# A change to a kernel

A Trainium2 kernel in Tile. Each change is traced through the code before it is run; then its result is given, and at the end why.

## The inputs

From the reference program:

~~~python
D_MODEL = 1024
BATCH = 1
SEQ = 1024
DEPTH = 2
DEC_BATCH = 8
DEC_SEQ = 8
PAST_LEN = 8192
PAGE_SIZE = 128
N_MIXERS = 2
N_HGRN = (DEPTH + 1) // 2
N_RWKV = DEPTH // 2
MIX_W = D_MODEL
HG_HEADS = 8
HG_DK = MIX_W // HG_HEADS
HG_DV = MIX_W // HG_HEADS
HG_CHUNK = 64
RW_N = 64
RW_HEADS = MIX_W // RW_N
RW_DECAY_LORA = 64
RW_ICL_LORA = 64
RW_VRES_LORA = 32
RW_LNX_EPS = 64e-5
MEM_LEN = 256
X_HEADS = 4
X_DH = 128
CROSS_W = X_HEADS * X_DH
BRANCH_W = MIX_W + CROSS_W
IN_COLS = 3 * MIX_W + CROSS_W + BRANCH_W
NORM_EPS = 1e-6
LOG_FLOOR = 1e-30
kernel_name = 'hgrn2_rwkv7_memxattn_decode_step'
F32 = jnp.float32
_first_inputs = setup_inputs
_narrow_inputs = setup_inputs
~~~

The reference program's inputs, by name, type and shape:

~~~text
x_prompt: float32 [1, 1024, 1024]
x_sample: float32 [8, 8, 1024]
mem_prompt: float32 [1, 256, 1024]
state_hgrn: float32 [1, 8, 8, 128, 128]
state_rwkv: float32 [1, 8, 16, 64, 64]
state_shift: float32 [1, 8, 1024]
cache_mem_k: float32 [2, 8, 256, 4, 128]
cache_mem_v: float32 [2, 8, 256, 4, 128]
norm_g: float32 [2, 1024]
w_in: float32 [2, 1024, 5120]
w_out: float32 [2, 1536, 1024]
mem_norm_g: float32 [2, 1024]
w_mem_kv: float32 [2, 1024, 1024]
hg_lb: float32 [1, 1024]
hg_onorm_g: float32 [1, 128]
rw_mu: float32 [1, 5, 1024]
rw_w0: float32 [1, 1024]
rw_w1: float32 [1, 1024, 64]
rw_w2: float32 [1, 64, 1024]
rw_a0: float32 [1, 1024]
rw_a1: float32 [1, 1024, 64]
rw_a2: float32 [1, 64, 1024]
rw_v0: float32 [0, 1024]
rw_v1: float32 [0, 1024, 32]
rw_v2: float32 [0, 32, 1024]
rw_kk: float32 [1, 1024]
rw_ka: float32 [1, 1024]
rw_rk: float32 [1, 16, 64]
rw_lnx_g: float32 [1, 1024]
rw_lnx_b: float32 [1, 1024]
final_g: float32 [1024]
~~~

## The kernel

This version passes the check below. Parts that the changes do not touch are left out, as marked.

~~~python
import math
from contextlib import ExitStack
import concourse.bass as bass
import concourse.tile as tile
from concourse import mybir
from concourse.masks import make_identity
from concourse._compat import with_exitstack
F32 = mybir.dt.float32
F32R = mybir.dt.float32r
I32 = mybir.dt.int32
AF = mybir.ActivationFunctionType
ALU = mybir.AluOpType
AX = mybir.AxisListType
PSUM = bass.MemoryType.PSUM
# ... lines 15 to 20 left out
T = TP + TS
KT = D // 128
NTT = 9
PCS = [(0, 384), (384, 384), (768, 320)]
# ... lines 25 to 36 left out
PLAN, PLAN2 = [[(x[0], int(x[1:])) for x in l.split()] for l in (
# ... lines 38 to 40 left out
ENG = dict(wm="gpsimd", um="gpsimd", vb="gpsimd", om="gpsimd", oa="gpsimd", bk0="gpsimd", bk1="vector", arA="gpsimd", arR="gpsimd", bx="vector", de="vector", ys="gpsimd", yr="vector", arC="gpsimd", sm="gpsimd", sa="vector", snm="vector", sna="vector", bkt="scalar", xm="scalar", ye="scalar")
# ... lines 42 to 69 left out
def setup(ctx, tc, g):
# ... lines 71 to 76 left out
    def open_psum(ng=3):
        g.psr.close()
        g.psg = g.psr.enter_context(tc.tile_pool(name="psg", bufs=ng, space=PSUM, reuse_waits="tile"))
        g.psm = g.psr.enter_context(tc.tile_pool(name="psm", bufs=8 - ng, space=PSUM, reuse_waits="tile"))
    g.open_psum = open_psum
    open_psum()
    g.sm = ctx.enter_context(tc.tile_pool(name="sm", bufs=6))
    c = g.cst
    g.ident = c.tile([128, 128], F32, name="ident")
    make_identity(nc, g.ident)
    g.mixT = g.dram.tile([BW, T], F32, name="mixT")
    g.brT = g.dram.tile([BW, T], F32, name="brT")
    g.x1 = g.dram.tile([T, D], F32, name="x1")
    g.vtk = g.dram.tile([T, D], F32, name="vtk0")
    g.kv1 = [g.dram.tile([128, XH, MEM], F32, name=f"kv1{j}") for j in range(2)]
    es = ExitStack()
    vp = es.enter_context(tc.tile_pool(name="vrp", bufs=1))
    vr = vp.tile([128, 128], F32, name="vrows")
    srcs = [g.norm_g.rearrange("a (k p) -> (a k) p", p=128),
            g.mem_norm_g.rearrange("a (k p) -> (a k) p", p=128),
            g.rw_mu.rearrange("o a (k p) -> (o a k) p", p=128),
            g.rw_w0.rearrange("a (k p) -> (a k) p", p=128),
            g.rw_a0.rearrange("a (k p) -> (a k) p", p=128),
            g.rw_kk.rearrange("a (k p) -> (a k) p", p=128),
            g.rw_ka.rearrange("a (k p) -> (a k) p", p=128),
            g.rw_rk.rearrange("a (k h) p -> (a k) (h p)", h=2),
            g.rw_lnx_g.rearrange("a (k p) -> (a k) p", p=128),
            g.rw_lnx_b.rearrange("a (k p) -> (a k) p", p=128)]
    names = ["ng", "mg", "mu", "w0", "a0", "kk", "ka", "rk", "lg", "lb"]
    r = 0
    g.vo = {}
    for nm, s in zip(names, srcs):
        n = s.shape[0]
        nc.sync.dma_start(out=vr[r:r + n, :], in_=s)
        g.vo[nm] = r
        r += n
    pv = g.psm.tile([128, 512], F32, name="pv", tag="m")
    nc.tensor.transpose(pv[:, :128], vr, g.ident)
    g.vec = c.tile([128, 128], F32, name="vec")
    nc.vector.tensor_copy(g.vec, pv[:, :128])
    sh = vp.tile([64, 128], F32, name="sh")
    nc.sync.dma_start(out=sh, in_=g.state_shift[0].rearrange("b (k p) -> (b k) p", p=128))
    pv = g.psm.tile([128, 64], F32, name="psh", tag="m")
    nc.tensor.transpose(pv, sh, g.ident[:64, :64])
    g.shT = c.tile([128, 64], F32, name="shT")
    nc.vector.tensor_copy(g.shT, pv)
    g.omu = c.tile([128, 48], F32, name="omu")
    nc.vector.tensor_scalar(g.omu, g.vec[:, g.vo["mu"]:g.vo["mu"] + 48], -1.0, 1.0, op0=ALU.mult, op1=ALU.add)
    es.close()
    g.onorm = c.tile([128, 1], F32, name="onorm")
    nc.gpsimd.dma_start(out=g.onorm, in_=g.hg_onorm_g.rearrange("a p -> p a"))
def pool(g, name, bufs, side="left"):
    return g.tc.tile_pool(name=name, bufs=bufs, side=side, reuse_waits="tile")
def sigmoid_ps(g, s, ps):
    nc = g.nc
    nc.vector.tensor_scalar(s, ps, -EXTOP, None, op0=ALU.max)
    nc.scalar.activation(s, s, AF.Exp, scale=-1.0)
    nc.scalar.activation(s, s, AF.Ln, bias=1.0)
    nc.scalar.activation(s, s, AF.Exp, scale=-1.0)
def vcol(g, nm, i):
    o = g.vo[nm] + i
    return g.vec[:, o:o + 1]
def rstd_of(g, ss, n, scale, eps, p=128, sm=None):
    nc = g.nc
    sm, w = (sm, 16) if sm else (g.sm, 9)
    v = sm.tile([128, w], F32, name="rv", tag="rv")
    nc.vector.tensor_scalar(v[:p, :n], ss, scale, eps, op0=ALU.mult, op1=ALU.add)
    y = sm.tile([128, w], F32, name="ry", tag="ry")
# ... lines 145 to 154 stand in the diff
    ss = g.sm.tile([128, 8], F32, name="ss", tag="ss")
    nc.scalar.activation(xs[:p], x[:p], AF.Square, accum_out=ss[:p, 0:1])
    r = rstd_of(g, ss[:p, 0:1], 1, 1.0 / D, EPS, p)
    nc.vector.tensor_scalar(xs[:p], x[:p], r, None, op0=ALU.mult)
def split(g, hi, lo, src, ehi="act", elo="pool"):
    nc = g.nc
    if ehi == "act":
        nc.scalar.activation(hi, src, AF.Copy)
    else:
        nc.vector.tensor_copy(hi, src)
    (nc.gpsimd if elo == "pool" else nc.vector).tensor_sub(lo, src, hi.bitcast(F32))
def load_w(g, pool, src, w, kt=KT, elo="pool", raws=2):
    nc = g.nc
    hi = pool.tile([128, kt, w], F32R, name="whi", tag="whi")
    lo = pool.tile([128, kt, w], F32R, name="wlo", tag="wlo")
    raw = pool.tile([128, kt, w], F32, name="wraw", tag="wraw", bufs=raws)
    nc.sync.dma_start(out=raw, in_=src.rearrange("(k p) c -> p k c", p=128))
    split(g, hi, lo, raw, elo=elo)
    return hi, lo
def mm3(g, out, ah, al, bh, bl, first, last):
    nc = g.nc
    nc.tensor.matmul(out, ah, bh, start=first, stop=False)
    nc.tensor.matmul(out, ah, bl, start=False, stop=False)
    nc.tensor.matmul(out, al, bh, start=False, stop=last)
def gemm_cm(g, w, xh, xl, pieces, evac, m=128, c0=0):
    wh, wl = w
    nk = wh.shape[1]
    for t0, n in pieces:
        ps = g.psg.tile([128, 512], F32, name="pg", tag="g")
        for k in range(nk):
            mm3(g, ps[:m, :n], wh[:, k, c0:c0 + m], wl[:, k, c0:c0 + m],
                xh(k)[:, t0:t0 + n], xl(k)[:, t0:t0 + n], k == 0, k == nk - 1)
        evac(ps[:m, :n], t0, n)
def gemm_ko(g, w, xh, xl, evac):
    nc = g.nc
    wh, wl = w
    nk = wh.shape[1]
    ps = [g.psg.tile([128, 512], F32, name="pg", tag="g") for _ in PCS]
    for k in range(nk):
        for a, x, first, last in ((wh, xh, k == 0, False), (wh, xl, False, False), (wl, xh, False, k == nk - 1)):
            for z, (t0, n) in zip(ps, PCS):
                nc.tensor.matmul(z[:, :n], a[:, k], x(k)[:, t0:t0 + n], start=first, stop=last)
    for z, (t0, n) in zip(ps, PCS):
        evac(z[:, :n], t0, n)
def build_hT(g, xsrc, layer, hi, lo, sp):
    nc = g.nc
    gb = g.vec[:, g.vo["ng"] + layer * KT:g.vo["ng"] + (layer + 1) * KT]
    for i in range(NTT):
        p = rows(i)
        x = sp.tile([128, D], F32, name="xin", tag="xin", bufs=4)
        nc.sync.dma_start(out=x[:p], in_=xsrc(i))
        xs = sp.tile([128, D], F32, name="xs", tag="xs", bufs=2)
        norm_rows(g, xs, x, p)
        h = sp.tile([128, KT, 128], F32, name="hf", tag="hf", bufs=2)
        for b in range(2):
            ps = g.psm.tile([128, 4, 128], F32, name="pt", tag="m")
            for j in range(4):
                k = 4 * b + j
                nc.tensor.transpose(ps[:, j, :p], xs[:p, 128 * k:128 * k + 128], g.ident[:p, :p])
            nc.vector.tensor_tensor(h[:, 4 * b:4 * b + 4, :p], ps[:, :, :p],
                                    gb[:, 4 * b:4 * b + 4, None].to_broadcast([128, 4, p]), op=ALU.mult)
        sl = (slice(None), slice(None), slice(128 * i, 128 * i + p))
        split(g, hi[sl], lo[sl], h[:, :, :p], elo="dve")
def memory_kv(g, mp, sp, kT0, v0):
    nc = g.nc
    xs = [sp("mxs")[:, :D] for _ in range(2)]
# ... lines 221 to 224 left out
    for layer in range(2):
# ... lines 226 to 228 left out
        for i in range(2):
            h = sp("mx")[:, :D].rearrange("p (k t) -> p k t", t=128)
            for b in range(2):
                ps = g.psm.tile([128, 4, 128], F32, name="pt", tag="m")
# ... lines 233 to 235 left out
                nc.vector.tensor_tensor(h[:, 4 * b:4 * b + 4], ps, gb[:, 4 * b:4 * b + 4, None].to_broadcast([128, 4, 128]),
                                        op=ALU.mult)
            sl = (slice(None), slice(None), slice(128 * i, 128 * i + 128))
            split(g, mh[sl], ml[sl], h)
# ... lines 240 to 251 left out
        for src, dst, out in ((kT, ko, g.o_ck), (vT, v, g.o_cv)):
            for i in range(2):
                ps = g.psm.tile([128, 4, 128], F32, name="pt", tag="m")
# ... lines 255 to 261 left out
def softmax_rows(g, pool, ps, nblk, layer, rowmask=None):
# ... lines 263 to 266 left out
    nm = g.sm.tile([128, 2], F32, name="nm", tag="nm")
    nc.vector.tensor_scalar(nm[:, :nblk], mx[:, :nblk], -QS, None, op0=ALU.mult)
    sm = g.sm.tile([128, 2], F32, name="smx", tag="smx")
    for b in range(nblk):
        nc.scalar.activation(P[:, b, :], ps[:, b, :], AF.Exp, bias=nm[:, b:b + 1], scale=QS,
                             accum_out=sm[:, b:b + 1])
    ri = g.sm.tile([128, 2], F32, name="ri", tag="ri")
    nc.vector.reciprocal(ri[:, :nblk], sm[:, :nblk])
    if rowmask is not None:
        nc.vector.tensor_mul(ri[:, :nblk], ri[:, :nblk], rowmask)
    for b in range(nblk):
        nc.vector.tensor_scalar(P[:, b, :], P[:, b, :], ri[:, b:b + 1], None, op0=ALU.mult)
# ... lines 279 to 281 left out
    ps = g.psx.tile([128, 2, MEM], F32, name="pxs", tag="x")
# ... lines 283 to 295 left out
class Cross:
    def __init__(self, g, layer, xh, xl, xk, xc, kT=None, v=None):
        self.g, self.layer, self.xh, self.xl, self.xk, self.xc = g, layer, xh, xl, xk, xc
        place = lambda t, nm: (t or xk.tile([128, 1024], F32, name=nm))[:, :1024]
# ... lines 300 to 315 left out
    def sample(self, bs, sp):
        g, nc, pool, layer = self.g, self.g.nc, self.xc, self.layer
        grp, bb, n = bs[0] // 4, bs[0] % 4, len(bs)
        ts = slice(32 * grp, 32 * grp + 32)
        ps = g.psx.tile([128, n, MEM], F32, name="pss", tag="x")
        vcs = []
        for x, b in enumerate(bs):
# ... lines 323 to 359 left out
def hgrn_masks(g, c):
    nc = g.nc
    si = c.tile([128, 32], I32, name="si")
    ti = c.tile([128, 32], I32, name="ti")
    xi = c.tile([128, 32], I32, name="xi")
    nc.gpsimd.iota(si, pattern=[[0, 32]], base=0, channel_multiplier=1)
    nc.gpsimd.iota(ti, pattern=[[1, 32]], base=0, channel_multiplier=0)
    nc.vector.tensor_scalar(si, si, 31, None, op0=ALU.bitwise_and)
# ... lines 368 to 373 left out
    base = c.tile([128, 32], F32, name="mbase")
    nc.vector.tensor_mul(base, a, u)
    lev = c.tile([128, 4, 32], I32, name="mlev")
    for n, h in enumerate((2, 4, 8, 16)):
# ... lines 378 to 381 left out
    return base, lev
def batch_masks(g):
    nc, c = g.nc, g.cst
    with pool(g, "bmt", 1) as tmp:
        pi, bi, t = (tmp.tile([128, 8], I32, name=nm) for nm in ("pi", "bi", "pq"))
        nc.gpsimd.iota(pi, pattern=[[0, 8]], base=0, channel_multiplier=1)
        nc.gpsimd.iota(bi, pattern=[[1, 8]], base=0, channel_multiplier=0)
        nc.vector.tensor_scalar(t, pi, 63, 3, op0=ALU.bitwise_and, op1=ALU.logical_shift_right)
        g.blk = c.tile([128, 8], F32, name="blk")
        nc.vector.tensor_tensor(g.blk, t, bi, op=ALU.is_equal)
        nc.vector.tensor_scalar(t, pi, 31, 3, op0=ALU.bitwise_and, op1=ALU.logical_shift_right)
        g.bmask = c.tile([128, 8], F32, name="bmask")
        nc.vector.tensor_tensor(g.bmask, t, bi, op=ALU.is_equal)
def hgrn_layer(ctx, g):
# ... lines 396 to 421 left out
    with pool(g, "xk", 1, "right") as xk:
        cr = Cross(g, 0, xh, xl, xk, None)
        with pool(g, "mem", 2, "right") as mp, pool(g, "ms", 8, "right") as ms:
            memory_kv(g, mp, lambda nm: slot(ms, nm), cr.kT, cr.v)
# ... lines 426 to 429 left out
        with pool(g, "hm", 1, "right") as hm, pool(g, "h2", 1, "right") as h2, pool(g, "xc", 1, "right") as xc, \
                pool(g, "hq", 1, "right") as hq, pool(g, "hs", BF["hs"], "right") as hs:
            cr.xc = xc
            hslot = lambda nm, b=0: hs.tile([128, 1024], F32, name=nm, tag="s")
# ... lines 434 to 438 left out
            def gate(j, ms):
# ... lines 440 to 444 left out
                def ev(ps, t0, n):
                    m, c = ms[t0 // 512], slice(t0 % 512, t0 % 512 + n)
# ... lines 447 to 489 left out
def slot(pool, nm):
    return pool.tile([128, T], F32, name=nm, tag="s")
def hgrn_head(g, hd, wp, xh, xl, h2, hq, mbase, mlev, att, atts, oT):
    nc = g.nc
    own = lambda nm, tag: hq.tile([128, HW[1]], F32, name=nm, tag=tag, bufs=BF[tag])
# ... lines 495 to 510 left out
    def ev_f(ps, t0, n):
        a, s = t0 // 512, slice(t0 % 512, t0 % 512 + n)
# ... lines 513 to 517 left out
        nc.vector.tensor_scalar(z, ps, -1.0, CAP, op0=ALU.mult, op1=ALU.min)
        nc.scalar.activation(l, l, AF.Exp, scale=-1.0)
        nc.scalar.activation(l, l, AF.Ln, bias=1.0)
# ... lines 521 to 525 left out
def hgrn_half(g, hd, half, h2, own, mbase, mlev, qk, zn, lt, vv, att, atts, oT, S):
    nc = g.nc
    N, nt = HW[half], 4
    mt = lambda nm, *shape, p=128: h2.tile([p, *shape], F32, name=nm, tag=nm, bufs=BF[nm])
    q, k, zn, lt = qk[:, :N], qk[:, QW:QW + N], zn[:, :N], lt[:, :N]
    f = own("f", "lt")[:, :N]
    nc.scalar.activation(f, lt, AF.Exp, scale=-1.0)
    kb = own("kb", "kb")[:, :N]
    nc.scalar.activation(kb[:, 1::2], zn[:, 1::2], AF.Exp)
    nc.vector.tensor_sub(zn, zn, lt)
    nc.scalar.activation(kb[:, 0::2], zn[:, 0::2], AF.Exp)
    nc.vector.tensor_mul(q[:, 1::2], q[:, 1::2], f[:, 1::2])
    nc.scalar.activation(k[:, 1::2], zn[:, 1::2], AF.Exp)
    cmp = mt("cmp", 5, 32)
    def diag_mms(lh, rh, sample):
        ps = g.ph["l"].tile([128, 5, 32], F32, name="plev", tag="m")
        for c in range(5 if sample else 4):
            for qd in range(4 if c < 4 else 2):
                o = 128 * c + 32 * qd
                nc.tensor.matmul(ps[32 * qd:32 * qd + 32, c, :], lh[:, o:o + 32], rh[:, o:o + 32],
                                 start=True, stop=True)
        return ps
    ps = diag_mms(kb, q, half)
    nc.vector.tensor_tensor(cmp[:, :4], ps[:, :4], mbase[:, None, :].to_broadcast([128, 4, 32]), op=ALU.mult)
    if half:
        nc.vector.tensor_tensor(cmp[:64, 4], ps[:64, 4], mbase[:64], op=ALU.mult)
# ... lines 552 to 558 left out
    nc.vector.tensor_tensor(two(q), two(q), two(f)[:, :, 0:1].to_broadcast([128, N // 2, 2]), op=ALU.mult)
    nc.vector.tensor_mul(k[:, 0::2], kb[:, 0::2], f[:, 1::2])
    def grow(h):
        n = N if h < LS else 512
        d, e = dec[h][:, :n // h], dec[2 * h][:, :n // (2 * h)]
        if h > 1:
# ... lines 565 to 567 left out
            nc.vector.tensor_tensor(v, v, w[:, :, :, None].to_broadcast([128, 2, n // (2 * h), h]), op=ALU.mult)
        nc.vector.tensor_mul(e, d[:, 0::2], d[:, 1::2])
    grow(1)
    for n, h in enumerate((2, 4, 8, 16)):
        ps = diag_mms(k, q, half and h < 8)
        nc.vector.copy_predicated(cmp[:, :4], mlev[:, n:n + 1, :].to_broadcast([128, 4, 32]), ps[:, :4])
# ... lines 574 to 576 left out
    for qd in range(4):
        s = slice(32 * qd, 32 * qd + 32)
# ... lines 579 to 581 left out
    ps = g.ph["l"].tile([128, 4, 32], F32, name="plev", tag="m")
# ... lines 583 to 587 left out
    for qd in (0, 2):
        s = slice(32 * qd, 32 * qd + 32)
        nc.scalar.activation(att[s, :, 32 * qd + 32:32 * qd + 64], ps[s], AF.Copy)
    grow(32)
    ps = g.ph["l"].tile([64, 4, 64], F32, name="plev", tag="m")
# ... lines 593 to 607 left out
    for c in range(4):
# ... lines 609 to 611 left out
        else:
            nc.vector.scalar_tensor_tensor(Sn, Ss[-1], eb[:, c:c + 1], pd[:, c, :], op0=ALU.mult, op1=ALU.add)
# ... lines 614 to 643 left out
    for j, s0 in enumerate(S0):
        vx = mt("vx", 4, 128, p=64)
        nc.vector.tensor_tensor(vx, vv[:64, 4:5].to_broadcast([64, 4, 128]),
                                g.blk[:64, 4 * j:4 * j + 4, None].to_broadcast([64, 4, 128]), op=ALU.mult)
        nc.vector.tensor_tensor(s0, s0, ebs[:, 4 * j:4 * j + 4, None].to_broadcast([128, 4, 128]), op=ALU.mult)
# ... lines 649 to 652 left out
def hgrn_norm_out(g, h2, po, n, p, dst):
    nc = g.nc
    sq = h2.tile([128, 4, 128], F32, name="sq", tag="sq", bufs=1)
    nc.scalar.activation(sq[:p, :n], po[:p, :n], AF.Square)
    ss = g.sm.tile([128, 8], F32, name="ss", tag="ss")
    nc.vector.tensor_reduce(ss[:p, :n], sq[:p, :n], axis=AX.X, op=ALU.add)
    r = rstd_of(g, ss[:p, :n], n, 1.0 / 128, EPS, p)
    on = h2.tile([128, 4, 128], F32, name="on", tag="on", bufs=1)
    nc.vector.tensor_tensor(on[:p, :n], po[:p, :n], r[:, :, None].to_broadcast([p, n, 128]), op=ALU.mult)
# ... lines 662 to 664 left out
    nc.scalar.activation(dst, pt.rearrange("p a b -> p (a b)"), AF.Copy, scale=g.onorm)
class NextNorm:
# ... lines 667 to 673 left out
    def __call__(self, i, p, x, xs):
# ... lines 675 to 677 left out
        for b in range(2):
            ps = g.psm.tile([128, 4, 128], F32, name="pt", tag="m")
# ... lines 680 to 683 left out
            if i < 8:
                nc.vector.tensor_tensor(Hp[:, 4 * b:4 * b + 4, 1 + 128 * i:129 + 128 * i], ps,
                                        gk.to_broadcast([128, 4, 128]), op=ALU.mult)
            else:
                for j in range(4):
                    nc.vector.tensor_scalar(Hs[:, 4 * b + j, :, 1:], ps[:, j, :64].rearrange("p (b s) -> p b s", s=LS),
                                            gb[:, 4 * b + j:4 * b + j + 1], None, op0=ALU.mult)
    def last_rows(self, tmp):
# ... lines 692 to 696 left out
        ps = g.psm.tile([128, 128], F32, name="pl", tag="m")
# ... lines 698 to 701 left out
def load_out_w(g, layer, pl, raws, ks):
    nc = g.nc
    out = {}
    for n, k in enumerate(ks):
# ... lines 706 to 710 left out
        split(g, hi, lo, raw, elo="dve" if k % 3 or layer == 0 and ODVE else "pool")
        out[k] = (hi, lo)
    return out
class BranchTile:
# ... lines 715 to 718 left out
    def load(self, ks):
        g, nc, pl, p = self.g, self.g.nc, self.pl, rows(self.i)
        ts = slice(128 * self.i, 128 * self.i + p)
        rd = lambda t, c: t.rearrange("(k c) t -> c k t", c=128)[:, c, ts]
        for k0 in ks[::4]:
            c = slice(k0, k0 + 4)
# ... lines 725 to 730 left out
            split(g, self.hi[:, c, :p], self.lo[:, c, :p], br[:, :, :p], elo="dve")
def out_proj(g, layer, ws, orp, orb, done, first=None, xp=None):
    nc, tc = g.nc, g.tc
    late = None
    for n, i in enumerate(SEQ):
        p = rows(i)
        ts = slice(128 * i, 128 * i + p)
# ... lines 738 to 747 left out
            src = g.x1[ts, :]
        nc.sync.dma_start(out=x[:p], in_=src)
        ps = [g.psm.tile([128, 512], F32, name="pout", tag="m") for _ in range(2)]
        for k in KS:
            wh, wl = ws[k]
            for a, w, first, last in ((bh, wh, k == KS[0], False), (bh, wl, False, False), (bl, wh, False, k == KS[-1])):
                for c in range(2):
                    nc.tensor.matmul(ps[c][:p], a[:, k, :p], w[:, 512 * c:512 * c + 512], start=first, stop=last)
        for c in range(2):
            nc.vector.tensor_add(x[:p, 512 * c:512 * c + 512], x[:p, 512 * c:512 * c + 512], ps[c][:p])
        xs = lambda: orp.tile([128, D], F32, name="xs", tag="xs", bufs=1)
        if layer == 0:
            nc.sync.dma_start(out=g.x1[ts, :], in_=x[:p])
            if late:
                done(*late, xs())
            late = (i, p, x)
        else:
            done(i, p, x, xs())
    return late
KAP = math.exp(-0.5)
def rwkv_masks(g, rc, c):
    nc = g.nc
    BF16 = mybir.dt.bfloat16
    si = c.tile([128, 64], I32, name="rsi")
    ti = c.tile([128, 64], I32, name="rti")
    xi = c.tile([128, 64], I32, name="rxi")
    nc.gpsimd.iota(si, pattern=[[0, 64]], base=0, channel_multiplier=1)
    nc.gpsimd.iota(ti, pattern=[[1, 64]], base=0, channel_multiplier=0)
    nc.vector.tensor_scalar(si, si, 63, None, op0=ALU.bitwise_and)
    nc.vector.tensor_tensor(xi, si, ti, op=ALU.bitwise_xor)
    m = g.rmask = rc.tile([128, 2, 128], F32, name="rm")
    for e in range(2):
        nc.vector.tensor_tensor(m[:, e, 64 - 64 * e:128 - 64 * e], ti, si, op=ALU.is_gt)
        nc.vector.tensor_tensor(m[:, e, 64 * e:64 * e + 64], ti, si, op=ALU.is_ge)
    b = c.tile([128, 64], F32, name="rb")
    nc.vector.tensor_scalar(b, xi, LS, None, op0=ALU.is_lt)
    g.rmask_s = rc.tile([128, 128], F32, name="rms")
    nc.vector.tensor_tensor(g.rmask_s.rearrange("p (a t) -> p a t", a=2), m[:, 0].rearrange("p (a t) -> p a t", a=2),
                            b[:, None, :].to_broadcast([128, 2, 64]), op=ALU.mult)
    g.smask = rc.tile([128, 512], BF16, name="smask")
    nc.vector.memset(g.smask, 1.0)
    nc.vector.memset(g.smask[:, 0:512:64], 0.0)
    g.smask_s = rc.tile([128, 256], BF16, name="smask_s")
    nc.vector.memset(g.smask_s, 1.0)
    nc.vector.memset(g.smask_s[:, 0:256:LS], 0.0)
    g.BKz = [rc.tile([128, 2, 4, 4, 64], F32, name=f"BKz{k}") for k in range(2)]
    for k in range(2):
        for h in range(2):
            nc.gpsimd.memset(g.BKz[k][HV[1 - h], h], 0.0)
    g.Xc = rc.tile([128, 16, 16], F32, name="Xc")
    nc.vector.memset(g.Xc, 0.0)
    nc.vector.memset(g.Xc.rearrange("p r t -> p (r t)")[:, 0:256:17], 1.0)
    g.N1p = rc.tile([128, 16, 32], F32, name="N1p")
    for q in range(4):
        s = slice(32 * q, 32 * q + 32)
        nc.vector.tensor_copy(g.N1p[s], g.ident[s, None, s].to_broadcast([32, 16, 32]))
    g.m16 = rc.tile([128, 32], I32, name="m16")
    nc.gpsimd.iota(g.m16, pattern=[[0, 32]], base=0, channel_multiplier=1)
    nc.vector.tensor_scalar(g.m16, g.m16, 16, 4, op0=ALU.bitwise_and, op1=ALU.logical_shift_right)
    g.bm = rc.tile([128, 2], F32, name="bm")
    nc.vector.tensor_copy(g.bm[:, 1:2], g.m16[:, 0:1])
    nc.vector.tensor_scalar(g.bm[:, 0:1], g.bm[:, 1:2], -1.0, 1.0, op0=ALU.mult, op1=ALU.add)
    nc.vector.memset(g.m16[:, 16:], 0)
def key_consts(g, rc, sp):
    nc = g.nc
    ob = rc.tile([128, 2], F32, name="ob")
# ... lines 814 to 821 stand in the diff
    nc.vector.tensor_scalar(g.omka, g.vec[:, g.vo["ka"]:g.vo["ka"] + KT], -1.0, 1.0, op0=ALU.mult, op1=ALU.add)
    g.rkb = sp.tile([128, KT, 2], F32, name="rkb")
    nc.vector.tensor_tensor(g.rkb, ob[:, None, :].to_broadcast([128, KT, 2]),
                            g.vec[:, g.vo["rk"]:g.vo["rk"] + KT, None].to_broadcast([128, KT, 2]), op=ALU.mult)
def rwkv_layer(ctx, g, nn, left):
    nc, tc = g.nc, g.tc
    dr = g.dram
    g.sgw = dr.tile([D, T], F32, name="sgw")
    g.agT = dr.tile([D, T], F32, name="agT")
    g.kkT = dr.tile([D, T], F32, name="kkT")
    g.bbT = dr.tile([D, T], F32, name="bbT")
    g.k2T = dr.tile([D, T], F32, name="k2T")
    g.rTr = dr.tile([D, T], F32, name="rTr")
    g.vtk = dr.tile([T, D], F32, name="vtk")
    g.gT = dr.tile([BW, T], F32, name="gT")
    wp = g.wp
    Hp, Hs = nn.Hp, nn.Hs
    es = ExitStack()
    sp = ctx.enter_context(pool(g, "spare", 1, "right"))
    g.bs = sp.tile([128, 9, 16], F32, name="bs")
    rp = es.enter_context(pool(g, "ring", 1, "right"))
    ev = es.enter_context(pool(g, "ev", EV, "right"))
    mxs = ExitStack()
    kc = mxs.enter_context(pool(g, "kc", 1, "right"))
    mx = mxs.enter_context(pool(g, "mx", 2, "right"))
    omu = g.omu
    zb = kc.tile([128, 512], mybir.dt.bfloat16, name="zb0")
    nc.vector.memset(zb, 0.0)
    g.open_psum(6)
    def evslot(nm="evs"):
        return slot(ev, nm)
    g.mixes = 1
    def rslot(t, i, dt=F32R):
        return (sp if 4 <= i < 7 else rp).tile([128, T], dt, name=t, tag=f"{t}{i}")
    def mix(m, pieces=((0, T),)):
        hs, ls = zip(*[[rslot(t, (8 * g.mixes + k) % 11) for t in ("xhi", "xlo")] for k in range(KT)])
        g.mixes += 1
        x = (lambda k: hs[k]), (lambda k: ls[k])
        if m is not None:
            for t0, n in pieces:
                blend(m, hs, ls, t0, n)
        return x
    def parts(k, t0, n):
        t1 = min(t0 + n, TP)
        yield slice(t0, t1), Hp[:, k, 1 + t0:1 + t1], Hp[:, k, t0:t1], lambda t: t
        if t0 + n == T:
            yield slice(TP, T), Hs[:, k, :, 1:], Hs[:, k, :, :LS], lambda t: t.rearrange("p (b s) -> p b s", s=LS)
    def own(x, t0, n, dve=False):
        for k in range(KT):
            for c, h, _, f in parts(k, t0, n):
                split(g, f(x[0](k)[:, c]), f(x[1](k)[:, c]), h, elo="dve" if dve or k % 2 else "pool")
    def blend(m, hs, ls, t0, n):
        for k in range(KT):
            x = mx.tile([128, T], F32, name="xm", tag="xm")
            for c, h, hq, f in parts(k, t0, n):
                if k % 2:
                    nc.scalar.activation(f(x[:, c]), h, AF.Identity, scale=omu[:, m * KT + k:m * KT + k + 1])
                else:
                    nc.vector.tensor_scalar(f(x[:, c]), h, omu[:, m * KT + k:m * KT + k + 1], None, op0=ALU.mult)
                nc.vector.scalar_tensor_tensor(f(x[:, c]), hq, vcol(g, "mu", m * KT + k), f(x[:, c]), op0=ALU.mult, op1=ALU.add)
            c = slice(t0, t0 + n)
            split(g, hs[k][:, c], ls[k][:, c], x[:, c], elo="dve" if k % 2 else "pool")
    tc.keep_in_program_order(nc.scalar.preload_act_table_set("sigmoid_and_others"))
    with pool(g, "lora", LB, "right") as lp:
        def hilo(nm, src):
            h = wp.tile([128, D], F32R, name=nm + "h", tag="whi")
            l = wp.tile([128, D], F32R, name=nm + "l", tag="wlo")
            split(g, h, l, src, elo="dve")
# ... lines 890 to 895 left out
        for nm, v in (("l1a", omu), ("l1b", muv)):
            sc = wp.tile([128, KT, 2, 64], F32, name="l1s", tag="wraw", bufs=2)
            for z, m in enumerate((1, 4)):
                nc.vector.tensor_tensor(sc[:, :, z], raw[:, :, z], v[:, m * KT:m * KT + KT, None].to_broadcast([128, KT, 64]), op=ALU.mult)
            l1.append(hilo(nm, sc.rearrange("p k z c -> p (k z c)")))
        xh, xl = mix(None)
        ph, pl = ev.tile([128, T], F32R, name="ph", tag="s")[:, :1024].rearrange("p (a k t) -> a p k t", a=2, t=TS)
        for k in range(KT):
            f = lambda t: t[:, k].rearrange("p (b s) -> p b s", s=LS)
            split(g, f(ph), f(pl), Hs[:, k, :, :LS], elo="dve")
        t1 = evslot("t1")
        th = lp.tile([128, T], F32R, name="th", tag="th")
        tl = lp.tile([128, T], F32R, name="tl", tag="tl")
        nx = evslot("nx")
        nc.vector.memset(nx[:, 0:1], 0.0)
        for t0, n in PCS:
# ... lines 912 to 917 left out
            for z, (wh, wl) in enumerate(l1):
                o, w = (pq, m) if z else (ps, n)
                for k in range(KT):
                    ks, x = slice(128 * k, 128 * k + 128), slice(t0, t0 + w)
                    for i, (a, v) in enumerate(((wh, xh), (wh, xl), (wl, xh))):
                        nc.tensor.matmul(o[:, :w], a[:, ks], v(k)[:, x], start=k + i == 0,
                                         stop=(k, i) == (KT - 1, 2) and (z == 1 or not smp))
            for k in range(KT if smp else 0):
                wh, wl = l1[1]
                ks = slice(128 * k, 128 * k + 128)
                for i, (a, v) in enumerate(((wh, ph), (wh, pl), (wl, ph))):
                    nc.tensor.matmul(ps[:, m:n], a[:, ks], v[:, k], start=False, stop=(k, i) == (KT - 1, 2))
            c = slice(t0, t0 + n)
# ... lines 931 to 935 left out
            split(g, th[:, c], tl[:, c], t1[:, c], elo="dve")
        def outer(src, rs, ro, bias, dst):
# ... lines 938 to 941 left out
            for j in range(8):
                cs = slice(128 * j, 128 * j + 128)
                o = evslot()
                for t0, n in PCS:
                    ps = g.psg.tile([128, 512], F32, name="pg", tag="g")
                    mm3(g, ps[:, :n], l2h[:, cs], l2l[:, cs], th[:, t0:t0 + n], tl[:, t0:t0 + n], True, True)
                    nc.scalar.activation(o[:, t0:t0 + n], ps[:, :n], AF.Sigmoid, bias=vcol(g, bias, j))
# ... lines 949 to 954 left out
    kp = kps.enter_context(pool(g, "kp", 2, "right"))
    key_consts(g, kc, sp)
    tc.keep_in_program_order(nc.scalar.preload_act_table_set("natural_log_exp_and_others"))
    def proj(col0, cols, xh, xl, dst, fn, after=None, gemm=gemm_ko, raws=2):
        late = None
        for j in cols:
# ... lines 961 to 969 left out
            gemm(g, w, xh, xl, *((PCS,) if gemm is gemm_cm else ()), evac)
# ... lines 971 to 977 left out
    proj(D, range(8), xh, xl, None, None, lambda j, o: key_direction(g, kp, j, o, evslot))
    xh, xl = mix(3)
    for c in range(4):
        ws = [load_w(g, wp, g.w_in[1, 512 * q:512 * q + 512, 2048 + 256 * c:2048 + 256 * c + 256], 256, kt=4) for q in range(2)]
        ps = [g.psg.tile([128, 2, 256], F32, name="pg", tag="g") for _ in range(5)]
        for j, z in enumerate(ps):
            p = 128 if j < 4 else 64
            nc.tensor.matmul(z[:p].rearrange("p a c -> p (a c)"), zb[:, :p], zb, start=True, stop=False)
        for k in range(KT):
            wh, wl = ws[k // 4]
            for i in range(NTT):
                p = rows(i)
                z, xi = ps[i // 2][:p, i % 2], slice(128 * i, 128 * i + p)
# ... lines 991 to 994 left out
        for j, z in enumerate(ps):
# ... lines 996 to 1010 left out
    pool_ps = lambda nm, n, st=g.psr, side="left": st.enter_context(
        tc.tile_pool(name=nm, bufs=n, space=PSUM, side=side, reuse_waits="tile"))
    psx = ExitStack()
    g.psm, g.psg, g.psx = pool_ps("psscore", 2, side="right"), pool_ps("psg", 3), pool_ps("psx", 3, psx)
# ... lines 1015 to 1020 left out
    seq = [Blk(g, i, P, n) for n, i in enumerate(RSEQ)]
# ... lines 1022 to 1029 left out
    with pool(g, "xk", 1) as xk, pool(g, "xc", 1) as xc:
# ... lines 1031 to 1033 left out
        fill = lambda nm, b: evslot(nm) if nm == "kcT" else spare[nm == "vc"][1 + b % 2]
# ... lines 1035 to 1053 left out
    with pool(g, "rl", 1, "right") as rl, pool(g, "sm2", 2, "right") as g.sm2:
# ... lines 1055 to 1063 left out
        g.zb = rl.tile([128, 128], mybir.dt.bfloat16, name="zb")
        nc.vector.memset(g.zb, 0.0)
        g.chain = [g.psg.tile([128, 4, 128], F32, name=f"chain{j}", tag="g") for j in range(2)]
        g.chainS = g.psg.tile([128, 4, 128], F32, name="chainS", tag="g")
        nc.vector.memset(g.chainS, 0.0)
        p1 = ExitStack()
        P["1"] = p1.enter_context(pool(g, "r1", 1, "right"))
        ops(0, "values")
        ops(1, "score", "tokens", "inverse")
        ops(2, "pre")
        pairs = list(range(8))
        for n, x in enumerate(seq):
            if n == SIN:
                smp.sample_in()
            with tc.high_priority():
                x.chain()
            ops(n + 1, "values")
            weave(seq[n + 1].merge_steps() if n + 1 < len(seq) else (), seq[n + 2].score_steps() if n + 2 < len(seq) else (), *WV)
            ops(n + 2, "tokens", "inverse")
            ops(n + 3, "pre")
            if n:
                seq[n - 1].out()
            if n > seq.index(smp) and pairs:
                smp.sample_out(pairs[:SOUT])
                pairs = pairs[SOUT:]
            if n == len(seq) - 2:
                pS.close()
                g.wp = ctx.enter_context(pool(g, "wp2", 2))
                owa, orb = ctx.enter_context(pool(g, "owA", 1)), ctx.enter_context(pool(g, "orb1", 1))
                first = BranchTile(g, 1, orb, SEQ[0])
                first.load(KS)
                ws = load_out_w(g, 1, owa, [(g.wp, {})], KS[:OWB])
        with tc.high_priority():
            seq[-1].out(True)
        p1.close()
        seq[-1].final_state()
        g.open_psum()
        with pool(g, "owB", 1, "right") as owb, pool(g, "orp", 2, "right") as orp, pool(g, "orb2", 1, "right") as ore:
            fg = owb.tile([128, D], F32, name="fg")
            nc.sync.dma_start(out=fg, in_=g.final_g.rearrange("(a d) -> a d", a=1).broadcast_to([128, D]))
            ws |= load_out_w(g, 1, owb, [(g.wp, {})], KS[OWB:])
            def final(i, p, x, xs):
                norm_rows(g, xs, x, p)
                nc.gpsimd.tensor_mul(xs[:p], xs[:p], fg[:p])
                dst = g.o_yp[0, 128 * i:128 * i + 128, :] if i < 8 else g.o_ys.rearrange("b s d -> (b s) d")
                nc.sync.dma_start(out=dst, in_=xs[:p])
            out_proj(g, 1, ws, orp, [orb, ore], final, first)
def copy(nc, eng, dst, src):
    if eng == "scalar":
        nc.scalar.activation(dst, src, AF.Copy)
    else:
        getattr(nc, eng).tensor_copy(dst, src)
def weave(a, b, na, nb):
    its, n = [iter(a), iter(b)], (na, nb)
    while its[0] or its[1]:
        for x in range(2):
            for _ in range(n[x]):
                if its[x] and next(its[x], 0) == 0:
                    its[x] = None
def key_direction(g, kp, pr, k, slot_):
    nc = g.nc
    cr = slice(128 * pr, 128 * pr + 128)
    kkw = vcol(g, "kk", pr)
    ag = slot_("ag")
    nc.sync.dma_start(out=ag, in_=g.agT[cr, :])
    k2 = slot_("k2")
# ... lines 1130 to 1153 stand in the diff
def bonus(g, pr, r, slot_):
    nc = g.nc
    k2 = slot_("k2")
    nc.sync.dma_start(out=k2, in_=g.k2T[128 * pr:128 * pr + 128, :])
    nc.vector.tensor_mul(k2, k2, r)
    pb = g.psm.tile([128, 9, 2], F32, name="pb", tag="m")
    for i in range(NTT):
        p = rows(i)
        nc.tensor.matmul(pb[:p, i, :], k2[:, 128 * i:128 * i + p], g.rkb[:, pr, :], start=True, stop=True)
    for r in ((slice(0, 128),), HV)[pr // 4]:
        nc.vector.tensor_copy(g.bs[HV[r == HV[0]] if pr >= 4 else r, :8, 2 * pr:2 * pr + 2], pb[r, :8])
    nc.vector.tensor_copy(g.bs[:64, 8, 2 * pr:2 * pr + 2], pb[:64, 8])
class Blk:
    def __init__(self, g, i, pools, at):
        self.g, self.pools, self.at = g, pools, at
        self.sample = i == 8
        self.E, self.t0, self.n, self.i = (1 if i == 8 else 2), 128 * i, rows(i), i
        self.prev = None
    def tile(self, nm, tag, *shape, p=128):
        return self.pools[WHERE.get(tag, "1")].tile([p, *shape], F32, name=nm, tag=tag, bufs=RB1.get(tag, 1))
    def spare(self, nm, tag, n):
        return self.pools["a"].tile([128, T], F32, name=nm, tag=tag)[:, :n]
    def slot(self, nm):
        return self.tile(nm, "s", 512)[:, :4 * self.n]
    def pre(self):
        self.AR, self.ec = [], []
        for k in range(2):
            self.pre_group(k)
    def pre_group(self, k):
        g = self.g
        nc = g.nc
        def ld(src, nm):
            t = self.slot(nm)
            nc.sync.dma_start(out=t.rearrange("p (c t) -> p c t", c=4),
                              in_=src[512 * k:512 * k + 512, self.t0:self.t0 + self.n].rearrange("(c p) t -> p c t", p=128))
            return t
        sg = ld(g.sgw, "sg")
        kk = ld(g.kkT, "kk")
        bb = ld(g.bbT, "bb")
        k2 = ld(g.k2T, "k2")
        a = self.at % 3
        AR = self.spare("AR", f"{('xhi', 'xlo')[k]}{4 + a}", 1024)
        AR = AR.rearrange("p (c e t) -> p c e t", c=4, t=64)
        self.AR.append(AR)
        BK = g.BKz[k]
        G = self.slot("G")
        nc.vector.tensor_tensor_scan(G, g.smask_s if self.sample else g.smask, sg, 0.0, op0=ALU.mult, op1=ALU.add)
        En, E1 = sg, G
        nc.scalar.activation(En, G, AF.Exp, scale=KAP)
        nc.scalar.activation(E1, G, AF.Exp, scale=-KAP)
        v4 = lambda t: t.rearrange("p (c e t) -> p c e t", c=4, t=64)
        ai, ri = (slice(1, 2), slice(0, 1)) if self.sample else (slice(1, 3), slice(0, 4, 3))[::1 - 2 * k]
        for h in range(2):
            getattr(nc, ENG["bk0"]).tensor_mul(BK[HV[h], h, :, ri, :], v4(k2)[HV[h]], v4(En)[HV[h]])
        r = ld(g.rTr, "r")
        for h in range(2):
            getattr(nc, ENG["bk1"]).tensor_mul(BK[HV[h], h, :, ai, :], v4(bb)[HV[h]], v4(En)[HV[h]])
        c = LS if self.sample else 64
        cut = lambda t: t.rearrange("p (c x s) -> p c x s", c=4, s=c)
        A = AR[:, :, 1, :].rearrange("p c (x s) -> p c x s", s=c) if self.sample else AR[:, :, ai, :]
        getattr(nc, ENG["arA"]).tensor_mul(A[:, :, :, 1:], cut(kk)[:, :, :, 1:], cut(E1)[:, :, :, :c - 1])
        getattr(nc, ENG["arC"]).tensor_copy(A[:, :, :, 0:1], cut(kk)[:, :, :, 0:1])
        getattr(nc, ENG["arR"]).tensor_mul(AR[:, :, ri, :], v4(r), v4(E1))
        ec = self.tile("ec", "ecs" if self.sample else "ec", 4, 8 if self.sample else 2)
        nc.scalar.activation(ec, cut(E1)[:, :, :, c - 1], AF.Copy)
        self.ec.append(ec)
# ... lines 1220 to 1225 left out
    def score_steps(self):
# ... lines 1227 to 1230 left out
        for k in range(2):
# ... lines 1232 to 1234 left out
            for e in range(E):
                for h in range(2):
                    ps = g.psm.tile([128, 4, 128], F32, name="psc", tag="m")
# ... lines 1238 to 1241 left out
                    nc.vector.tensor_tensor(Q[:, e, h], ps, m[:, None].to_broadcast([128, 4, 128]), op=ALU.mult)
# ... lines 1243 to 1246 left out
    def tokens(self):
# ... lines 1248 to 1251 left out
        for k in range(2):
# ... lines 1253 to 1258 left out
            for h in range(2):
                ps = g.psm.tile([128, E, 4, 64], F32, name="pbk", tag="m")
# ... lines 1261 to 1276 left out
    def inverse(self):
        g, E, Q = self.g, self.E, self.Q
        nc = g.nc
        quart = [(e, q, slice(64 * (1 - e) + 32 * q, 64 * (1 - e) + 32 * q + 32)) for e in range(E) for q in range(2)]
        al = slice(64, 128) if self.sample else slice(0, 128)
        na = 64 if self.sample else 128
        un = lambda k, e, s, c: Q[k][s, self.turn(e, k), :, :, c].rearrange("p h c t -> p (h c) t")
        ac = lambda e, o, n: slice(self.acol(e, 0).start + o, self.acol(e, 0).start + o + n)
        self.quart, self.un, self.ac = quart, un, ac
        Ld = self.tile("Ld", "Ld", 16, 32)
        for k in range(2):
            for e, q, s in quart:
                for b in range(2):
                    o = 16 * b + 8 * k
                    nc.scalar.activation(Ld[s, :, o:o + 8].rearrange("p t u -> p u t"), un(k, e, s, ac(e, 32 * q + 16 * b, 16)),
                                         AF.Copy, scale=g.bm[s, b:b + 1])
# ... lines 1293 to 1298 left out
        for t in range(1, 16):
            nc.vector.tensor_tensor(pd[al, :t, :t], Xc[al, :t, :t], L16[al, t:t + 1, :t].to_broadcast([na, t, t]), op=ALU.mult)
            nc.vector.tensor_reduce(Xc[al, :t, t], pd[al, :t, :t], axis=AX.X, op=ALU.add)
        XI = self.tile("XI", "Ld", 16, 2, 16)
        for b in range(2):
            nc.scalar.activation(XI[al, :, b], Xc[al], AF.Copy, scale=g.bm[al, b:b + 1])
# ... lines 1305 to 1309 left out
    def merge_steps(self):
# ... lines 1311 to 1315 left out
        tl = lambda nm: g.psi.tile([128, 16, 32], F32, name=nm, tag="i")
        def prods(nm, qs, out, lhs, rhs, evac):
            for k in range(0, len(qs), 2):
                zs = [(c, tl(nm)) for c in qs[k:k + 2]]
# ... lines 1320 to 1331 left out
        up = lambda s: slice(s.start + 32, s.stop + 32)
        prods("pn1", order, same, lambda u, e, q, s: Qu(u, e, s, 32 * q), lambda u, e, q, s: XN[s, u],
              lambda z, e, q, s: nc.vector.copy_predicated(N1[s], g.m16[s, None, :].to_broadcast([32, 16, 32]), z))
# ... lines 1335 to 1353 left out
        ps = g.psn.tile([128, NB, 64], F32, name="ps0", tag="n")
# ... lines 1355 to 1375 left out
    def chain(self):
# ... lines 1377 to 1381 left out
        for e in range(E):
# ... lines 1383 to 1388 left out
            def start(k):
                G = Gs[k]
                if not self.sample and not S:
                    nc.tensor.matmul(G, g.zb, g.zb[:, None, :].to_broadcast([128, 4, 128]), start=True, stop=False)
# ... lines 1393 to 1443 left out
            for k in range(2):
                pS = g.chainS
                if not self.sample:
# ... lines 1447 to 1451 left out
                    ecb = self.ec[k][:, :, e:e + 1].to_broadcast([128, 4, 128])
                    if S:
                        nc.vector.tensor_add(Sk, pS, S[k])
                        getattr(nc, ENG["sm"]).tensor_tensor(Sk, Sk, ecb, op=ALU.mult)
                    else:
                        nc.vector.tensor_tensor(Sk, pS, ecb, op=ALU.mult)
# ... lines 1458 to 1469 left out
    def final_state(self):
        g = self.g
        nc = g.nc
        for k in range(2):
            pf = g.psm.tile([128, 4, 128], F32, name="pf", tag="m")
# ... lines 1475 to 1481 left out
    def sample_out(self, pairs):
        g = self.g
        nc = g.nc
        for p in pairs:
# ... lines 1486 to 1491 left out
            for h in range(2):
                getattr(nc, ENG["bx"]).tensor_mul(bx[:, h], self.BKt[k][:, 0, j:j + 1, HV[h]].to_broadcast([128, NB, 64]),
                                     g.blk[:, :, None].to_broadcast([128, NB, 64]))
# ... lines 1495 to 1497 left out
            getattr(nc, ENG["de"]).tensor_mul(de, g.id2[:, None, :].to_broadcast([128, NB, 64]),
                                 self.ec[k][:, j, :, None].to_broadcast([128, NB, 64]))
# ... lines 1500 to 1506 left out
    def out_group(self, k, last):
        g, yv, n = self.g, self.yv[k], self.n
        nc = g.nc
        mul, add = [getattr(nc, "vector" if last else ENG[x]) for x in ("om", "oa")]
        heads = lambda t: t.rearrange("p c (h i) -> p (c h) i", h=2)
        free = {"vv": "xlo4 xlo5", "sqt": "xhi5 xhi6", "oT": "xlo6 xhi4"}
        o4 = lambda nm: (self.spare(nm, free[nm].split()[k], 512).rearrange("p (c i) -> p c i", c=4) if last
                         else self.tile(nm, "o4", 4, 128))
        vv = o4("vv")
        halves = [(self.rcol(e, k), slice(self.t0 + 64 * e, self.t0 + 64 * e + 64)) for e in range(self.E)]
        if self.turn(0, k) == 0:
            halves = [(slice(0, n), slice(self.t0, self.t0 + n))]
# ... lines 1519 to 1521 left out
        (nc.vector if last else getattr(nc, ENG["vb"])).tensor_mul(v, v, g.bs[:n, self.i, 8 * k:8 * k + 8, None].to_broadcast([n, 8, 64]))
        y = heads(yv[:n])
        mu = g.sm2.tile([128, 8], F32, name="gmu", tag="gmu")[:n]
        nc.vector.tensor_reduce(mu, y, axis=AX.X, op=ALU.add)
        nc.vector.tensor_scalar(mu, mu, 1.0 / 64, None, op0=ALU.mult)
        (nc.vector if last else getattr(nc, ENG["ys"])).tensor_tensor(y, y, mu[:, :, None].to_broadcast([n, 8, 64]), op=ALU.subtract)
        sqt = heads(o4("sqt")[:n])
        nc.scalar.activation(sqt, y, AF.Square)
        vs = g.sm2.tile([128, 8], F32, name="gvs", tag="gvs")[:n]
        nc.vector.tensor_reduce(vs, sqt, axis=AX.X, op=ALU.add)
        rs = rstd_of(g, vs, 8, 1.0 / 64, 64e-5, n, g.sm2)
        (nc.vector if last else getattr(nc, ENG["yr"])).tensor_tensor(y, y, rs[:, :, None].to_broadcast([n, 8, 64]), op=ALU.mult)
        mul.tensor_mul(yv[:n], yv[:n], g.lg[:n, 4 * k:4 * k + 4])
        add.tensor_add(yv[:n], yv[:n], vv[:n])
# ... lines 1536 to 1539 left out
        for j in range(4):
            for r, ts in halves:
                nc.scalar.activation(oT[:, j, ts.start - self.t0:ts.stop - self.t0], pt[:, j, r], AF.Identity,
                                     bias=vcol(g, "lb", 4 * k + j))
        nc.scalar.dma_start(out=g.mixT[512 * k:512 * k + 512, self.t0:self.t0 + n].rearrange("(c p) t -> p c t", p=128),
                            in_=oT[:, :, :n])
HV = (slice(0, 64), slice(64, 128))
# ... lines 1547 to 1563 left out
def kernel(**inputs):
# ... lines 1565 to 1575 left out
    for i, (_, shape) in enumerate(OUTS):
# ... lines 1577 to 1581 left out
~~~

## The check

Each version is built for the chip and then run in the instruction-level simulator with its race detector on. The run must end, and the outputs must be finite and agree with the reference within bounds. A version can fail by a data race, a semaphore race, a deadlock, NaN or inf, wrong values, a read of memory that it has not written, or a refusal by the build. The simulator fills memory that was never written with NaN and refuses most reads of bytes that still belong to an earlier tile. Tile gives a tile its slot at its first write; tiles of one tag take their slots in the order in which the code first writes them, while other ready work may be reordered; a deadlock over slots is found when the kernel is built.

## Change 1, to the kernel above

~~~diff
--- before.py
+++ after.py
@@ -145,10 +145,9 @@
     nc.scalar.activation(y[:p, :n], v[:p, :n], AF.Ln)
     nc.scalar.activation(y[:p, :n], y[:p, :n], AF.Exp, scale=-0.5)
     t = sm.tile([128, w], F32, name="rt", tag="rt")
-    nc.vector.tensor_mul(t[:p, :n], y[:p, :n], y[:p, :n])
-    nc.vector.tensor_mul(t[:p, :n], t[:p, :n], v[:p, :n])
-    nc.vector.tensor_scalar(t[:p, :n], t[:p, :n], -0.5, 1.5, op0=ALU.mult, op1=ALU.add)
-    nc.vector.tensor_mul(y[:p, :n], y[:p, :n], t[:p, :n])
+    nc.vector.tensor_mul(t[:p, :n], y[:p, :n], v[:p, :n])
+    nc.vector.scalar_tensor_tensor(t[:p, :n], t[:p, :n], -0.5, y[:p, :n], op0=ALU.mult, op1=ALU.mult)
+    nc.vector.scalar_tensor_tensor(y[:p, :n], t[:p, :n], 1.5, y[:p, :n], op0=ALU.add, op1=ALU.mult)
     return y[:p, :n]
 def norm_rows(g, xs, x, p):
     nc = g.nc
@@ -814,8 +813,16 @@
     nc.vector.memset(ob, 0.0)
     nc.vector.memset(ob[:64, 0:1], 1.0)
     nc.vector.memset(ob[64:, 1:2], 1.0)
-    g.oblk = rc.tile([128, 128], F32R, name="oblk")
-    nc.vector.tensor_copy(g.oblk.rearrange("p (h c) -> p h c", h=2), ob[:, :, None].to_broadcast([128, 2, 64]))
+    g.osel = rc.tile([128, 32], F32, name="osel")
+    nc.vector.tensor_copy(g.osel.rearrange("p (h c) -> p h c", h=2), ob[:, :, None].to_broadcast([128, 2, 16]))
+    g.bsel = rc.tile([128, 128], F32, name="bsel")
+    ri, ci = (rc.tile([128, 2], I32, name=nm) for nm in ("bri", "bci"))
+    nc.gpsimd.iota(ri, pattern=[[0, 2]], base=0, channel_multiplier=1)
+    nc.gpsimd.iota(ci, pattern=[[1, 2]], base=0, channel_multiplier=0)
+    nc.vector.tensor_scalar(ri, ri, 16, 4, op0=ALU.bitwise_and, op1=ALU.logical_shift_right)
+    rh = rc.tile([128, 2], F32, name="brh")
+    nc.vector.tensor_tensor(rh, ri, ci, op=ALU.is_equal)
+    nc.vector.tensor_scalar(g.bsel.rearrange("p (h c) -> p h c", h=2), rh[:, :, None].to_broadcast([128, 2, 64]), 1.0 / 16, None, op0=ALU.mult)
     g.c8 = rc.tile([128, 1], F32, name="c8")
     nc.vector.memset(g.c8, 8.0 * math.log(2.0))
     g.omka = rc.tile([128, KT], F32, name="omka")
@@ -1130,24 +1137,25 @@
     nc.scalar.activation(k2, ag, AF.Identity, scale=vcol(g, "ka", pr), bias=g.omka[:, pr:pr + 1])
     nc.gpsimd.tensor_mul(k2, k2, k)
     nc.sync.dma_start(out=g.k2T[cr, :], in_=k2)
-    for t0, n in PCS:
-        c = slice(t0, t0 + n)
-        tl = lambda nm, dt=F32: kp.tile([128, 384], dt, name=nm, tag=nm)[:, :n]
-        sh, sl, n2, rn = tl("sh", F32R), tl("sl", F32R), tl("n2"), tl("rn")
-        sq = n2
-        nc.scalar.activation(sq, k[:, c], AF.Square, scale=kkw)
-        split(g, sh, sl, sq)
-        ps = g.psm.tile([128, 512], F32, name="pn", tag="m")[:, :n]
-        nc.tensor.matmul(ps, g.oblk, sh, start=True, stop=False)
-        nc.tensor.matmul(ps, g.oblk, sl, start=False, stop=True)
-        nc.vector.tensor_scalar(n2, ps, 1e-24, None, op0=ALU.max)
-        nc.scalar.activation(rn, n2, AF.Ln, scale=2.0 ** 16)
-        nc.scalar.activation(rn, rn, AF.Exp, scale=-0.5, bias=g.c8)
-        nc.vector.tensor_mul(n2, n2, rn)
-        nc.vector.tensor_mul(n2, n2, rn)
-        nc.vector.tensor_scalar(n2, n2, -0.5, 1.5, op0=ALU.mult, op1=ALU.add)
-        nc.vector.tensor_mul(rn, rn, n2)
-        nc.vector.scalar_tensor_tensor(k[:, c], k[:, c], kkw, rn, op0=ALU.mult, op1=ALU.mult)
+    tl = lambda nm: kp.tile([128, 384], F32, name=nm, tag=nm)
+    n2, rn = tl("n2"), tl("rn")
+    ps = g.psm.tile([96, 384], F32, name="pn", tag="m")
+    for i, (t0, n) in enumerate(PCS):
+        sq = tl("sq")
+        nc.scalar.activation(sq, k[:, t0 + n - 384:t0 + n], AF.Square, scale=kkw)
+        nc.tensor.matmul(ps[32 * i:32 * i + 32], g.osel, sq, start=True, stop=True)
+    r = slice(0, 96)
+    nc.vector.tensor_scalar(n2[r], ps, 1e-24, None, op0=ALU.max)
+    nc.scalar.activation(rn[r], n2[r], AF.Ln, scale=2.0 ** 16)
+    nc.scalar.activation(rn[r], rn[r], AF.Exp, scale=-0.5, bias=g.c8[r])
+    nc.vector.tensor_mul(n2[r], n2[r], rn[r])
+    nc.vector.scalar_tensor_tensor(n2[r], n2[r], -0.5, rn[r], op0=ALU.mult, op1=ALU.mult)
+    nc.vector.scalar_tensor_tensor(rn[r], n2[r], 1.5, rn[r], op0=ALU.add, op1=ALU.mult)
+    for i, (t0, n) in enumerate(PCS):
+        c, q = slice(t0, t0 + n), slice(32 * i, 32 * i + 32)
+        ps = g.psm.tile([128, 384], F32, name="pr", tag="m")[:, :n]
+        nc.tensor.matmul(ps, g.bsel[q], rn[q, 384 - n:], start=True, stop=True)
+        nc.vector.scalar_tensor_tensor(k[:, c], k[:, c], kkw, ps, op0=ALU.mult, op1=ALU.mult)
         nc.vector.scalar_tensor_tensor(ag[:, c], ag[:, c], -1.0, k[:, c], op0=ALU.mult, op1=ALU.mult)
     nc.sync.dma_start(out=g.kkT[cr, :], in_=k)
     nc.sync.dma_start(out=g.bbT[cr, :], in_=ag)
~~~

### Trace

**Step 1. The diff, hunk by hunk.**
- Hunk 1, `rstd_of`: four Vector instructions become three on `sm` tiles `rv`, `ry`, `rt`, over `[:p, :n]`.
- Hunk 2, `key_consts`: `g.oblk` (F32R, 128x128) goes. `g.osel` [128,32], `g.bsel` [128,128], `bri`, `bci` and `brh` [128,2] enter pool `rc`, which is `kc`, bufs 1.
- kp tags `sh` and `sl` go and `sq` comes; `n2` and `rn` are allocated once per call. The PSUM tile `pn` is [96,384], and three tiles `pr` are [128,n], all of tag "m" in `psm`. The first loop's reads of `k` are windows 384 wide. The writes to `k` move to a second loop.

**Step 2. Is the new Newton step the same function?**
Old: t = y·y, t·v, 1.5 − 0.5t, then y·t. New: t = y·v, then `(t * -0.5) * y` = −0.5·v·y². The last line gives `(t + 1.5) * y`, the same polynomial up to rounding. `t` is written by `tensor_mul` before it is read. All operands are SBUF tiles starting at partition 0, so the different-quadrant hang in the Trainium skill's VectorE page has no subject here. Same-engine read-after-write needs a wait, and Tile emits it from the tracked accesses. The algebra is equal.

**Step 3. What does `osel` hold?**
`ob` is zeroed, then `ob[:64,0]=1` and `ob[64:,1]=1`. The copy takes `ob[:, :, None]` broadcast to [128,2,16] into `(h c)` with 32 = 2·16 columns. So osel[p, 16h+c] is 1 exactly when p lies in half h. All 32 columns are written.

**Step 4. What does `bsel` hold?**
`ri[p,j] = p` from pattern `[[0,2]]` with multiplier 1; `ci[p,j] = j`. After `bitwise_and` 16 and shift by 4: p=0 gives 0, p=16 gives 1, p=32 gives 0, p=48 gives 1, p=80 gives 1. `rh[p,j] = (bit4(p)==j)` in F32. bsel[p, 64h+c] = rh[p,h]/16, all 128 columns written.
The two index tiles come from a generator with `name=nm`; could they share one bufs=1 slot? `batch_masks` draws `pi`, `bi`, `t` in the same form, and `pi` and `bi` must both be alive for its results, so names separate them. The integer `tensor_scalar` keeps both ops bitwise on an int32 tile, and `is_equal` reads values of 0 and 1, exact in fp32.

**Step 5. Windows of the first loop.**
i=0: t0=0, n=384, window 0:384. i=1: 384:768. i=2: t0=768, n=320, window 704:1088, inside T=1088. Columns 704:768 are squared twice. Does the second read see a normalised `k`? Every `k` write is in the second loop, later in code, so the Square of i=2 reads original values; Tile orders the later write behind it. Each `sq` is 384 wide and fully written. Three `sq` tiles pass through two slots: the third waits only for matmul 0, which depends on nothing later.

**Step 6. The reduction matmuls.**
`ps[32*i:32*i+32]` with lhsT `g.osel` (K=128, M=32) and rhs `sq` (K=128, N=384). The output is 32 partitions by 1536 bytes, inside one 2 KiB bank. Output starts are 0, 32 and 64, legal column tiles. Each has `start=True`: can the second clear the first's bits? The PSUM page gives the zero region as bank times quadrants written, so each clears only its own quadrant, and each group is a single matmul anyway. Are three writes to one bank a collision? All use the full set of rows, and the page allows different column tiles in one bank on disjoint partitions. Operands are both F32, with no F32R producer needed.

**Step 7. Rows of `n2` and `rn`.**
`n2[r]` is written from all 96 rows of `ps`, each row filled in step 6. Ln, Exp and the Vector ops stay in `[r]`, with bias `g.c8[r]` of shape [96,1]. Rows 96 to 127 stay unwritten; are they read? The last `q` is 64:96, so no. Values: rn = exp(−0.5·ln(2^16·n2) + 8·ln2) = n2^−0.5. Then n2·rn, times −0.5·rn, plus 1.5, times rn is the previous refinement. At the floor 1e-24, rn is 1e12 and nothing overflows. Each Vector instruction has at most one PSUM input.

**Step 8. Spreading back.**
i=0: `bsel[0:32]` with `rn[0:32, 0:]` gives [128,384]. Output row 64h+c sums rows 16h..16h+15 of that quadrant, sixteen equal values each times 1/16, hence the norm factor of half h. i=1 uses partitions 32:64. i=2 uses 64:96 and columns 64:384; column 64 of the window starting at 704 is token 768, matching `c` = 768:1088. Widths agree at 320. lhsT and rhs start at the same partition each time, 0, 32 or 64.
These three use different row tiles. Could two write one bank concurrently, which the PSUM page warns of? Each `pr` is its own tile, and two live tiles do not share a bank. Reuse of a slot comes after the Vector read of the older tile.

**Step 9. PSUM slots.**
`g.open_psum(6)` leaves `psm` two slots. `pn` takes one and frees it after `tensor_scalar(... ps ...)`. `pr0` needs `rn`, hence after that read. `pr1` can take the other slot, and `pr2` waits for the multiply of `pr0`. That multiply needs `k` and `pr0` only. No tile is held while waiting for a later one, so no cycle appears.

**Step 10. Final multiply.**
`(k * kkw) * ps` with `k` in SBUF, `ps` in PSUM and `kkw` a [128,1] SBUF scalar, in place at the same indices. `ag` then takes −ag·k as before. The product into `k2` reads `k` before these writes, as the printed order gives.

**Step 11. Space and leftover names.**
kp drops from four tags of 1536 B to three, at two buffers: 3072 B less. kc grows by a couple of hundred bytes; the full total cannot be formed from the printed lines. `g.oblk` has no other printed use; left-out lines cannot be judged.

**Step 12. Weighing.**
No fault was met. The riskiest new access is the row-tiled read `rn[q, 384 - n:]` feeding separate banks. It is closed by `n2[r]`/`rn[r]` covering rows 0:96 and by each `pr` being a fresh `g.psm.tile`. What remains is a tight SBUF peak or an unseen user of `oblk`. The forecast is a pass.

Verdict before the run: it passes the check (chance of passing: 88 in 100).

### Result

The version passed the check. It also gave the right result on a Trainium2 chip.

## Why change 1 passed

A near version read memory that it had not written, or went out of bounds:

~~~text
RuntimeError: Attempt to read data for sbuf tensor n2_12043 (id: 1211) accessed memory that's potentially conflicting with
  - th_11191 (line 914, id: 1137)
~~~

From that version to this one:

~~~diff
--- before.py
+++ after.py
@@ -1143,9 +1143,8 @@
     for i, (t0, n) in enumerate(PCS):
         sq = tl("sq")
-        nc.scalar.activation(sq[:, :n], k[:, t0:t0 + n], AF.Square, scale=kkw)
-        nc.tensor.matmul(ps[32 * i:32 * i + 32, :n], g.osel, sq[:, :n], start=True, stop=True)
-    r, n = slice(0, 96), PCS[2][1]
-    nc.vector.tensor_scalar(n2[r, :n], ps[:, :n], 1e-24, None, op0=ALU.max)
-    nc.vector.tensor_scalar(n2[:64, n:], ps[:64, n:], 1e-24, None, op0=ALU.max)
+        nc.scalar.activation(sq, k[:, t0 + n - 384:t0 + n], AF.Square, scale=kkw)
+        nc.tensor.matmul(ps[32 * i:32 * i + 32], g.osel, sq, start=True, stop=True)
+    r = slice(0, 96)
+    nc.vector.tensor_scalar(n2[r], ps, 1e-24, None, op0=ALU.max)
     nc.scalar.activation(rn[r], n2[r], AF.Ln, scale=2.0 ** 16)
     nc.scalar.activation(rn[r], rn[r], AF.Exp, scale=-0.5, bias=g.c8[r])
@@ -1156,5 +1155,5 @@
         c, q = slice(t0, t0 + n), slice(32 * i, 32 * i + 32)
         ps = g.psm.tile([128, 384], F32, name="pr", tag="m")[:, :n]
-        nc.tensor.matmul(ps, g.bsel[q], rn[q, :n], start=True, stop=True)
+        nc.tensor.matmul(ps, g.bsel[q], rn[q, 384 - n:], start=True, stop=True)
         nc.vector.scalar_tensor_tensor(k[:, c], k[:, c], kkw, ps, op0=ALU.mult, op1=ALU.mult)
         nc.vector.scalar_tensor_tensor(ag[:, c], ag[:, c], -1.0, k[:, c], op0=ALU.mult, op1=ALU.mult)
~~~

The risky bytes are the third piece's short row. `PCS` ends with (768, 320), yet `nc.scalar.activation(rn[r], n2[r], AF.Ln, scale=2.0 ** 16)` reads all 384 columns of partitions 0 to 95. The window `k[:, t0 + n - 384:t0 + n]` becomes 704:1088 for that piece, so `sq` is full. Each matmul fills 384 columns of its 32 partitions, and `nc.vector.tensor_scalar(n2[r], ps, ...)` writes every byte that Ln reads. Columns 704:768 are only computed twice. `rn[q, 384 - n:]` then starts at column 64, which is token 768.

The near version wrote `n2[r, :n]` with n = 320 and `n2[:64, n:]`. Partitions 64 to 95, columns 320 to 383, stayed unwritten: 64 fp32, or 256 bytes, per partition. The whole-width Ln still read them. The message names a read of `n2` that meets `th`, a tile of the `lora` pool. It does not name the reading instruction, but Ln is the first printed read of those bytes, so it is the likely one. That the near version's later use, `rn[q, :n]`, skipped those columns did not help. The deciding rule comes from the stated check and the message: a read of bytes that still belong to an earlier tile is refused in most cases, even if the result is discarded.

The trace in hindsight. The forecast was right. Steps 5 to 7 decided it: the 704:1088 window, N=384 in each matmul, and `n2[r]` written from a full `ps`. Step 12 ranks the read of `rn[q, 384 - n:]` as the riskiest; the near version broke earlier, at the full-width read of `n2[r]`, which steps 6 and 7 close. The result settles the open doubts of steps 11 and 12: the space fits, and nothing needed `g.oblk`. It also bears out step 4's reading that the two index tiles do not share a slot, and step 8's separate banks, the latter on the chip as well. Step 11 rested on left-out lines.

To carry over. When pieces of unequal length are packed into one rectangular tile and processed at full width, check that the shortest piece's row is written in every column that a later instruction reads, used or not, and that the read-back offset matches where its data was placed.
